# A change to a kernel

A Trainium2 kernel in Tile. Each change is traced through the code before it is run; then its result is given, and at the end why.

## The inputs

From the reference program:

~~~python
D_MODEL = 1024
BATCH = 1
SEQ = 512
DEPTH = 2
CTX_LEN = 256
GRID_W = 64
HEAD_DIM = 64
ATTN_HEADS = 8
ATTN_KV_HEADS = 2
ATTN_GROUP = ATTN_HEADS // ATTN_KV_HEADS
WINDOW = 128
ATTN_BLOCK = 128
RET_HEADS = 8
RET_DK = 64
RET_DV = 64
RET_CHUNK = 128
FOURIER_GROUPS = 4
FOURIER_DIM = 128
ATTN_WIDTH = ATTN_HEADS * HEAD_DIM
KV_WIDTH = ATTN_KV_HEADS * HEAD_DIM
RET_QK_WIDTH = RET_HEADS * RET_DK
RET_WIDTH = RET_HEADS * RET_DV
FOURIER_WIDTH = FOURIER_GROUPS * FOURIER_DIM
N_BRANCH = 3
IN_WIDTHS = (ATTN_WIDTH, KV_WIDTH, KV_WIDTH, RET_QK_WIDTH, RET_QK_WIDTH, RET_WIDTH, RET_WIDTH, FOURIER_WIDTH, N_BRANCH * D_MODEL)
IN_COLS = sum(IN_WIDTHS)
N_GROUPS = 4
EXPERTS_PER_GROUP = 8
N_EXPERTS = N_GROUPS * EXPERTS_PER_GROUP
TOP_K = 2
EXPERT_HIDDEN = 512
MOE_BLOCK = 128
ROPE_BASE = 10000.0
NORM_EPS = 1e-6
GN_EPS = 1e-5
kernel_name = "hybrid_flow_backbone"
F32 = jnp.float32
_drawn_inputs = setup_inputs
def setup_inputs(seed: int = 0) -> dict:
    key = jax.random.key(seed)
    ks = jax.random.split(key, 24)
    D = D_MODEL
    nrm = lambda k, shape, s: jax.random.normal(k, shape, F32) * s
    base_logit = jnp.asarray(np.log(2.0 ** (5 + np.arange(RET_HEADS)) - 1.0).astype(np.float32))
    return {
        'x': nrm(ks[0], (BATCH, SEQ, D), 1.0),
        'c': nrm(ks[1], (BATCH, D), 1.0),
        'ctx': nrm(ks[2], (BATCH, CTX_LEN, D), 1.0),
        'c_ctx': nrm(ks[3], (D,), 1.0),
        'norm_mix': 1.0 + nrm(ks[4], (DEPTH, D), 0.05),
        'norm_ffn': 1.0 + nrm(ks[5], (DEPTH, D), 0.05),
        'w_ada': nrm(ks[6], (DEPTH, D, 6 * D), 0.5 * D ** -0.5),
        'b_ada': nrm(ks[7], (DEPTH, 6 * D), 0.02),
        'w_in': nrm(ks[8], (DEPTH, D, IN_COLS), D ** -0.5),
        'attn_sink': nrm(ks[9], (DEPTH, ATTN_HEADS), 0.5),
        'ret_decay_fwd': base_logit[None, :] + nrm(ks[10], (DEPTH, RET_HEADS), 0.1),
        'ret_decay_bwd': base_logit[None, :] + nrm(ks[11], (DEPTH, RET_HEADS), 0.1),
        'w_branch_attn': nrm(ks[12], (DEPTH, ATTN_WIDTH, D), ATTN_WIDTH ** -0.5),
        'w_branch_fourier': nrm(ks[13], (DEPTH, FOURIER_WIDTH, D), FOURIER_WIDTH ** -0.5),
        'w_branch_ret': nrm(ks[14], (DEPTH, RET_WIDTH, D), RET_WIDTH ** -0.5),
        'w_out': nrm(ks[15], (DEPTH, D, D), D ** -0.5),
        'w_router_group': nrm(ks[16], (DEPTH, D, N_GROUPS), D ** -0.5),
        'b_router_group': nrm(ks[17], (DEPTH, N_GROUPS), 0.01),
        'w_router_expert': nrm(ks[18], (DEPTH, D, N_EXPERTS), D ** -0.5),
        'b_router_expert': nrm(ks[19], (DEPTH, N_EXPERTS), 0.01),
        'w_exp_gate': nrm(ks[20], (DEPTH, N_EXPERTS, D, EXPERT_HIDDEN), D ** -0.5),
        'w_exp_up': nrm(ks[21], (DEPTH, N_EXPERTS, D, EXPERT_HIDDEN), D ** -0.5),
        'w_exp_down': nrm(ks[22], (DEPTH, N_EXPERTS, EXPERT_HIDDEN, D), EXPERT_HIDDEN ** -0.5),
        'norm_final': 1.0 + nrm(ks[23], (D,), 0.05),
    }
def setup_inputs(seed=0):
    import zlib
    import numpy as np
    out = dict(_drawn_inputs(seed))
    spreads = {}
    factors = {'attn_sink': 25.303, 'b_router_group': 35.15, 'b_router_expert': 6.661}
    for name, (base, spread) in spreads.items():
        noise = np.random.default_rng([zlib.crc32(name.encode()), seed]).standard_normal(out[name].shape)
        drawn = base * np.exp(spread * noise) if base else spread * noise
        out[name] = __import__('jax').numpy.asarray(drawn.astype(out[name].dtype))
    for name, factor in factors.items():
        out[name] = (out[name] * factor).astype(out[name].dtype)
    return out
~~~

## The kernel

This version passes the check below. Parts that the changes do not touch are left out, as marked.

~~~python
import math
from contextlib import ExitStack
import numpy as np
import concourse.bass as bass
import concourse.tile as tile
from concourse import mybir
from concourse._compat import with_exitstack
F32 = mybir.dt.float32
R32 = mybir.dt.float32r
I32 = mybir.dt.int32
U32 = mybir.dt.uint32
AF = mybir.ActivationFunctionType
OP = mybir.AluOpType
AX = mybir.AxisListType
ET = mybir.EngineType
PSUM = bass.MemoryType.PSUM
DRAM = bass.MemoryType.DRAM
D = 1024
NT = 6
SYNC = mybir.DependencyInfo(mybir.DependencyClass.Sync, mybir.DependencyReason.DATA)
T = 768
NE = 32
NEG = -1.0e30
BIG = 4194304.0
NSL = (1, 2)
SLOTS = ([4, 6, 5, 4, 4, 4] + [3] * 6 + [2] * 16 + [1] * 4, [3] * 2 + [4] * 4 + [3] * 3 + [2] * 8 + [1] * 15)
T1_CA, T1_SA, T1_CR, T1_SR = 0, 512, 1024, 1536
T1_KA, T1_VA, T1_CEN = 0, 768, 1536
M_5, M_2, M_MID = 0, 128, 640
T2_LAT, T2_CTX, T2_CF, T2_ALT, T2_ALTC, T2_ROW, T2_ROWC, T2_N = 0, 1024, 1280, 1536, 1540, 1542, 1799, 1928
CP, _o = {}, 0
for _k, _n in (("ident", 128), ("tri", 128), ("iota1", 64), ("iota0", 32), ("i64", 16), ("kcon", 96), ("tok2", 6),
               ("hbm2", 2), ("zc", 2), ("bo", 2)):
    CP[_k] = (_o, _o + _n)
    _o += _n
T3_E1, T3_E2, T3_XF, T3_XB = 0, 128, 256, 384
def bcast_rows(ap_row, n, p=128):
    return bass.AP(tensor=ap_row.tensor, offset=ap_row.offset, ap=[[0, p], [1, n]])
def bmid(ap, n):
    return ap.unsqueeze(1).broadcast_to([ap.shape[0], n, ap.shape[1]])
def blast(ap, n):
    k = len(ap.shape)
    return ap.unsqueeze(k).broadcast_to(list(ap.shape) + [n])
@with_exitstack
def tile_backbone(ctx: ExitStack, tc: tile.TileContext, a: dict, out: bass.AP, stop=None, dbg=None):
    nc = tc.nc
    PE, ACT, DVE, POOL, SP = nc.tensor, nc.scalar, nc.vector, nc.gpsimd, nc.sync
    big = ctx.enter_context(tc.tile_pool(name="big", bufs=20))
    raws = ctx.enter_context(tc.tile_pool(name="raws", bufs=4))
    hls = ctx.enter_context(tc.tile_pool(name="hls", bufs=3))
    w2 = ctx.enter_context(tc.tile_pool(name="w2", bufs=7))
    cst = ctx.enter_context(tc.tile_pool(name="cst", bufs=1))
    sm = ctx.enter_context(tc.tile_pool(name="sm", bufs=2))
    psmm = ctx.enter_context(tc.tile_pool(name="psmm", bufs=3, space=PSUM))
    pssc = ctx.enter_context(tc.tile_pool(name="pssc", bufs=2, space=PSUM))
    pstr = ctx.enter_context(tc.tile_pool(name="pstr", bufs=2, space=PSUM))
    psov = ctx.enter_context(tc.tile_pool(name="psov", bufs=1, space=PSUM))
    drp = ctx.enter_context(tc.tile_pool(name="drp", bufs=1, space=DRAM))
    cnt = [0]
    def nm(s):
        cnt[0] += 1
        return f"{s}_{cnt[0]}"
    def unit(name, dtype=F32, n=2048):
        return big.tile([128, n], dtype, name=nm(name), tag="c8")
    def W2(name, n=512, dtype=F32):
        return w2.tile([128, n], dtype, name=nm(name), tag="w2")
    def ps(pool, tag):
        return pool.tile([128, 512], F32, name=nm(tag), tag=tag)
    def psm():
        return ps(psmm, "mm")
    def pss():
        return ps(pssc, "sc")
    def pst():
        return ps(pstr, "tr")
    def pso():
        return ps(psov, "ov")
    def small(n, name, dtype=F32, bufs=2):
        return sm.tile([128, n], dtype, name=nm(name), tag=name, bufs=bufs)
    def const(n, name, src=None, dtype=F32):
        t = cst.tile([128, n], dtype, name=name)
        if src is not None:
            SP.dma_start(t, src)
        return t
    mod_d = drp.tile([2, 2, 6144], F32, name="mod_d")
    h2_d = [drp.tile([2 * n, 512], F32, name=f"h2_d{n}") for n in (768, 512)]
    y_d = [drp.tile([4 * n, 512], F32, name=f"y_d{n}") for n in (768, 512)]
    x_d = drp.tile([512, 1024], F32, name="x_d")
# ... lines 88 to 92 left out
    ACT.dma_start(cp, a["cp"])
    for i, src in enumerate((a["x"][0:256, :], a["x"][256:512, :], a["ctx"])):
        ACT.dma_start(xin[i].rearrange("p (t c) -> p t c", t=2), src.rearrange("(t p) c -> p t c", p=128))
    ident, tri, iota1, iota0, i64 = (cp[:, CP[k][0]:CP[k][1]] for k in ("ident", "tri", "iota1", "iota0", "i64"))
    tok2, hbm2, zc, bo = (cp[:, CP[k][0]:CP[k][1]] for k in ("tok2", "hbm2", "zc", "bo"))
    kcon = cp[:, CP["kcon"][0]:CP["kcon"][1]].rearrange("p (k e) -> p k e", k=3)
    cs = cst.tile([128, 8 * 32], F32, name="cs", tag="V_")
# ... lines 100 to 107 left out
    def rsqrt(dst, src, n):
        POOL.tensor_tensor(dst, src, mhalf[:, 0:n], op=OP.pow)
    def ada_part(l, q, kc, acc, start, stop):
        w = unit("wada")
        SP.dma_start(w, a["w_ada"][l, q, kc])
        for c in range(4):
            PE.matmul(acc[c * 32:c * 32 + 32, :], cs3[:, kc, :], w[:, c * 512:c * 512 + 512],
                      start=start, stop=stop, skip_group_check=True)
# ... lines 116 to 130 left out
    def ada_feature(l, row):
        a1 = const(16, f"a1_{l}")
        b1 = const(16, f"b1_{l}")
        t = pst()
        for s in range(4):
            PE.transpose(t[:, s * 128:s * 128 + 128], row[:, s * 128:s * 128 + 128], ident)
        tv = t.rearrange("p (s w h m) -> p s w h m", s=4, w=2, h=2)
        for st in range(2):
            for w, dst in ((0, b1), (1, a1)):
                dv = dst[:, st * 8:st * 8 + 8].rearrange("p (h s) -> p h s", h=2)
                DVE.tensor_copy(dv, tv[:, :, w, :, st].transpose([0, 2, 1]))
        ab[l] = (a1, b1)
    def ada_now(l, q):
        acc = pso()
        for kc in range(8):
            ada_part(l, q, kc, acc, kc == 0, kc == 7)
        row = cst.tile([128, 512], F32, name=nm("arow"), tag="arow")
        SP.dma_start(row, a["b_ada"][l, q])
        DVE.tensor_tensor(row, acc, row, op=OP.add)
        ada_finish(l, q, row)
    def ada_steps():
        for l, q in ((0, 1), (0, 2), (1, 0), (1, 1)):
            row = cst.tile([128, 512], F32, name=nm("arow"), tag="arow")
# ... lines 154 to 161 left out
        row = cst.tile([128, 512], F32, name=nm("arow"), tag="arow")
# ... lines 163 to 181 left out
    def ada_step():
        next(ada_it, None)
    def mod_bcast(dst, l, st, which):
        SP.dma_start(dst, bcast_rows(mod_d[l, st:st + 1, which * 1024:which * 1024 + 1024], 1024))
    def split_load(src):
        r = raws.tile([128, 512], F32, name=nm("raw"), tag="raw")
        SP.dma_start(r, src)
        hl = hls.tile([128, 2, 512], R32, name=nm("hl"), tag="hl")
        ACT.copy(hl[:, 0], r)
        DVE.tensor_tensor(hl[:, 1], r, hl[:, 0].bitcast(F32), op=OP.subtract)
        return hl
    def split_to(dh, dl, src):
        ACT.copy(dh, src)
        DVE.tensor_tensor(dl, src, dh.bitcast(F32), op=OP.subtract)
# ... lines 196 to 202 left out
        for seg, xt, n, st in (parts if l == 0 else parts[::-1]):
# ... lines 204 to 228 left out
    def proj_pieces(l, todo):
        halves = [(i, hh) for i in range(len(todo)) for hh in range(2)]
        def load(j):
            i, hh = halves[j]
            return split_load(a["w_in"][l, todo[i][0], hh]).rearrange("p w (k c) -> p w k c", k=4)
        w = load(0)
        for j, (i, hh) in enumerate(halves):
            segs, use = todo[i][1:]
            if hh == 0:
                res = [psm() for _ in segs]
            nxt = load(j + 1) if j + 1 < len(halves) else None
            parts = [(o, s, range(4)) for o, s in zip(res, segs)]
            if len(parts) == 1:
                parts = [(*parts[0][0:2], range(0, 2)), (*parts[0][0:2], range(2, 4))]
            for m, (o, (h, lo, n), ks) in enumerate(parts):
                for k in ks:
                    kc = hh * 4 + k
                    wh, wl = w[:, 0, k, :], w[:, 1, k, :]
                    PE.matmul(o[:, 0:n], wh, h[kc], start=kc == 0, stop=False)
                    PE.matmul(o[:, 0:n], wh, lo[kc], start=False, stop=False)
                    PE.matmul(o[:, 0:n], wl, h[kc], start=False, stop=kc == 7)
                if hh and m == len(parts) - 1:
                    use([o[:, 0:n] for o, (_, _, n) in zip(res, segs)])
                yield
            w = nxt
    SWAP = [(i + 16) % 32 for i in range(32)]
    def rot(dst, p, cos, sin):
        s = W2("shuf")
        DVE.tensor_tensor(dst, p, cos, op=OP.mult)
        DVE.stream_shuffle(s, p, SWAP)
        POOL.tensor_tensor(s, s, sin, op=OP.mult)
        POOL.tensor_tensor(dst, dst, s, op=OP.add)
    def to_tokens(dst, src, segs, by=None):
        for lo, n in segs:
            t = pst()
            for i in range(n):
                if by is None:
                    PE.transpose(t[:, i * 128:i * 128 + 128], src(lo + i), ident)
                else:
                    PE.matmul(t[:, i * 128:i * 128 + 128], src(lo + i), by, start=True, stop=True)
            ACT.copy(dst[:, lo:lo + n, :], t[:, 0:n * 128].rearrange("p (i c) -> p i c", i=n))
# ... lines 270 to 273 left out
        DVE.tensor_tensor(e, e, x, op=OP.max)
        ACT.activation(e, e, AF.Exp, scale=-1.0)
        DVE.tensor_scalar(z, e, 2.0, None, op0=OP.add)
        DVE.reciprocal(z, z)
        DVE.tensor_tensor(z, z, e, op=OP.mult)
        DVE.tensor_tensor(z2, z, z, op=OP.mult)
# ... lines 280 to 283 left out
        DVE.tensor_tensor(p, p, z, op=OP.mult)
        DVE.tensor_scalar(z, x, 0.0, None, op0=OP.min)
        DVE.scalar_tensor_tensor(dst, p, -2.0, z, op0=OP.mult, op1=OP.add)
    decay = {}
    def decay_logs(l):
        dec = small(16, "dec", bufs=1)
        SP.dma_start(dec, bcast_rows(a["dec"][l:l + 1], 16))
        lg = cst.tile([128, 16], F32, name=f"lg{l}", tag="lg")
        log_sigmoid(lg, dec, 16)
        decp = small(8, "decp", bufs=1)
        for hf in range(2):
            src = a["decp"][l, hf:hf + 1]
            SP.dma_start(decp[hf * 64:hf * 64 + 64, :],
                         bass.AP(tensor=src.tensor, offset=src.offset, ap=[[0, 64], [1, 8]]))
        lgp = cst.tile([128, 8], F32, name=f"lgp{l}", tag="lgp")
        log_sigmoid(lgp, decp, 8)
        g128 = cst.tile([128, 8], F32, name=f"g128{l}", tag="g128")
        ACT.activation(g128, lgp, AF.Exp, scale=128.0)
        Z = cst.tile([128, 16], F32, name=f"Z{l}", tag="Z")
        DVE.tensor_scalar(Z[:, 0:8], lg[:, 0:8], zc[:, 0:1], None, op0=OP.mult)
        DVE.tensor_scalar(Z[:, 8:16], lg[:, 8:16], zc[:, 1:2], None, op0=OP.mult)
        ACT.activation(Z, Z, AF.Exp)
        DVE.tensor_scalar(Z, Z, 0.125, None, op0=OP.mult)
        sink = cst.tile([128, 8], F32, name=f"sink{l}", tag="sink")
        SP.dma_start(sink, bcast_rows(a["sink"][l:l + 1], 8))
        nsink = cst.tile([128, 8], F32, name=f"nsink{l}", tag="nsink")
        DVE.tensor_scalar(nsink, sink, -1.0, None, op0=OP.mult)
        return lg, lgp, g128, Z, sink, nsink
    def decay_tables(lg, lgp):
        misc = unit("misc")
        t3 = W2("t3")
        SP.dma_start(t3, a["t3"])
        E1, E2 = t3[:, T3_E1:T3_E1 + 128], t3[:, T3_E2:T3_E2 + 128]
        Dt = misc[:, 0:1024].rearrange("p (h i) -> p h i", h=8)
        XI = misc[:, 1024:2048].rearrange("p (g d i) -> p g d i", g=4, d=2)
        for h in range(8):
            DVE.tensor_scalar(Dt[:, h, :], E1, lg[:, h:h + 1], None, op0=OP.mult)
            DVE.scalar_tensor_tensor(Dt[:, h, :], E2, lg[:, 8 + h:9 + h], Dt[:, h, :], op0=OP.mult, op1=OP.add)
        ACT.activation(misc[:, 0:1024], misc[:, 0:1024], AF.Exp)
        DVE.tensor_scalar(misc[:, 0:1024], misc[:, 0:1024], 0.125, None, op0=OP.mult)
        for p in range(4):
            for d in range(2):
                src = t3[:, T3_XF + d * 128:T3_XF + d * 128 + 128]
                ACT.activation(XI[:, p, d, :], src, AF.Exp, scale=lgp[:, p * 2 + d:p * 2 + d + 1])
        return Dt, XI
    def layer(l, xt_l, xt_c):
        full = l == 0
        NS = NSL[l]
        TL = [0, 1, 2, 3, 4, 5] if full else [2, 3, 4, 5]
        TN = len(TL) * 128
        lat, cx = make_h(l, xt_l, xt_c)
        both = [cx, lat]
# ... lines 336 to 340 left out
        CA, SA = rope[:, T1_CA:T1_CA + 512], rope[:, T1_SA:T1_SA + 512]
        CR, SR = rope[:, T1_CR:T1_CR + 512], rope[:, T1_SR:T1_SR + 512]
# ... lines 343 to 350 left out
        def o_tiles(b):
            oT[b] = [unit("oh" + b, R32), unit("ol" + b, R32)]
            if full:
                octx[b] = unit("oc" + b, R32)
        def o_ap(b, w, g, ctx_):
            if ctx_:
                return octx[b][:, (w * 4 + g) * 256:(w * 4 + g) * 256 + 256]
            return oT[b][w][:, g * 512:g * 512 + 512]
# ... lines 359 to 385 left out
        def ret_chain(p, st):
# ... lines 387 to 389 left out
            SD = rb[:, 0:1536].rearrange("p (h t i) -> p h t i", h=2, t=6)
# ... lines 391 to 397 left out
            def inner(lo, n):
                sc = [pss(), pss()]
                for i in range(n):
                    ts = slice((lo + i) * 128, (lo + i) * 128 + 128)
                    for h in range(2):
                        hs = slice(h * 64, h * 64 + 64)
                        PE.matmul(sc[h][:, i * 128:i * 128 + 128], k[hs, ts], q[hs, ts], start=True, stop=True)
                for h in range(2):
                    DVE.tensor_tensor(SD[:, h, lo:lo + n, :], sc[h][:, 0:n * 128].rearrange("p (t i) -> p t i", t=n),
                                      bmid(Dt[:, p * 2 + h, :], n), op=OP.mult)
# ... lines 408 to 480 left out
        def q_ap(g):
            return sa[g % 2][:, 1280:2048]
        def att_q(g, r):
            q = q_ap(g)
            rot(q[:, lsl], r[-1], CA, SA)
            if full:
                ACT.copy(q[:, csl], r[0])
        def att(k, g, qt):
            q = q_ap(g)
            S = sa[k % 3][:, 0:1280].rearrange("p (h n) -> p h n", h=2)
            PT = pa[k % 2][:, 0:1280].rearrange("p (u q) -> p u q", q=128)
# ... lines 492 to 496 left out
            W = nk * 128
# ... lines 498 to 558 left out
        def attention(fill, pieces):
            todo = [(g, qt) for g in range(4) for qt in ((2, 3, 4, 5, 0, 1) if full else (2, 3, 4, 5))]
            run, done = [], 0
            for k in range(len(todo) + 2):
                old = run[k - 2] if k >= 2 else iter(())
                new = att(k, *todo[k]) if k < len(todo) else iter(())
                run.append(new)
                next(new, None)
                next(old, None)
                next(new, None)
                next(old, None)
                while done < pieces and done * len(todo) <= k * pieces:
                    next(fill)
                    done += 1
                next(old, None)
        def fou_take(fu, r):
            for o, seg in zip(r, ([csl, lsl] if full else [lsl])):
                ACT.copy(fu[:, seg], o)
        def fou(g, fu, t2):
            fb = unit("fb")
            CF = t2[:, T2_CF:T2_CF + 256]
            def seg(u, N, o0, o1, tc_, talt, trow, c_):
                M = N // 2
                nt = M // 128
                fold = fb[:, o0:o0 + N].rearrange("p (w n) -> p w n", w=2)
                AB = fb[:, o1:o1 + N].rearrange("p (t w c) -> p t w c", t=nt, w=2)
# ... lines 585 to 589 left out
                for i in range(nt):
                    for w in range(2):
                        PE.matmul(o1_[:, (i * 2 + w) * 128:(i * 2 + w) * 128 + 128], fold[:, w, i * 128:i * 128 + 128],
                                  CF[:, w * 128:w * 128 + 128], start=True, stop=True)
                ACT.copy(fb[:, o1:o1 + N], o1_[:, 0:N])
                e, o = pss(), pss()
                PE.matmul(e[:, M + 4:M + 6], CF[:, 0:128], u[:, M:M + 2], start=True, stop=True)
                a_ = small(1, "ss")
                DVE.tensor_copy(a_, e[:, M + 4:M + 5])
                for i in range(nt):
                    PE.matmul(e[:, 0:M], AB[:, i, 0, :], tab[:, i, 0, :], start=i == 0, stop=i == nt - 1,
                              skip_group_check=True)
                for i in range(nt):
                    PE.matmul(e[:, M:M + 2], AB[:, i, 0, :], t2[:, talt + i * 2:talt + i * 2 + 2],
                              start=i == 0, stop=i == nt - 1, skip_group_check=True)
                for i in range(nt):
                    PE.matmul(o[:, 0:M], AB[:, i, 1, :], tab[:, i, 1, :], start=i == 0, stop=i == nt - 1)
                es = W2("es", M + 2)
                DVE.scalar_tensor_tensor(es[:, 0:M + 1], t2[:, trow:trow + M + 1], a_, e[:, 0:M + 1],
                                         op0=OP.mult, op1=OP.add)
                f = W2("ff", N)
                DVE.tensor_tensor(f[:, 0:M], es[:, 0:M], o[:, 0:M], op=OP.subtract)
                DVE.tensor_copy(f[:, M:M + 1], es[:, M:M + 1])
                DVE.tensor_tensor(f[:, M + 1:N], es[:, M - 1:0:-1], o[:, M - 1:0:-1], op=OP.add)
                split_to(o_ap("F", 0, g, c_), o_ap("F", 1, g, c_), f)
            seg(fu[:, lsl], 512, 0, 768, T2_LAT, T2_ALT, T2_ROW, False)
            if full:
                seg(fu[:, csl], 256, 512, 1280, T2_CTX, T2_ALTC, T2_ROWC, True)
        def kv():
            pc, pl = proj(l, 16, both)
            rot(ka[:, lsl], pl, CA, SA)
            ACT.copy(ka[:, csl], pc)
            yield
            pc, pl = proj(l, 17, both)
            vc, vl = W2("vac", 256), W2("val")
            ACT.copy(vc, pc)
            ACT.copy(vl, pl)
            yield
            to_tokens(va, lambda i: (vc[:, i * 128:i * 128 + 128] if i < 2 else vl[:, (i - 2) * 128:(i - 1) * 128]),
# ... lines 629 to 633 left out
        for _ in ret_proj(0, st):
            pass
        done = None
        for p in range(4):
# ... lines 638 to 641 left out
            for _ in (ret_proj(p + 1, nxt) if p < 3 else kv()):
                if done is not None:
                    next(done, None)
                    done = None
                next(chain, None)
            st, done = nxt, chain
        for _ in done:
            pass
        o_tiles("A")
        pa = [unit("pa"), unit("pa")]
        SP.dma_start(mask, a["t1"][:, 2048:3072])
        fuu = unit("fu")
        fus = [fuu[:, 0:768], fuu[:, 768:1536]]
        tiles = [(18 + g, qsegs, lambda r, g=g: att_q(g, r)) for g in (1, 2, 3)]
        tiles += [(22 + g, qsegs, lambda r, g=g: fou_take(fus[g], r)) for g in (0, 1)]
        attention(proj_pieces(l, tiles), 4 * len(tiles))
        o_tiles("F")
        t2 = unit("t2")
        SP.dma_start(t2[:, 0:T2_N], a["t2"])
        def gates(bi, d):
            res = []
            for o in proj(l, 26 + d * 3 + bi, qsegs):
                sg = W2("sg", o.shape[1])
                ACT.activation(sg, o, AF.Sigmoid)
                res.append(sg)
            return res
        ahead = []
        for g in range(4):
            if 0 < g < 3:
                fou_take(fus[(g + 1) % 2], proj(l, 22 + g + 1, qsegs))
            if g >= 2:
                ahead.append(gates(0, g - 2))
            fou(g, fus[g % 2], t2)
        if dbg is not None and stop == f"o{l}":
            for i, b in enumerate("RAF"):
                for w in range(2):
                    SP.dma_start(dbg[i, :, w * 2048:w * 2048 + 2048], oT[b][w].bitcast(F32))
                if full:
                    SP.dma_start(dbg[i, :, 4096:6144], octx[b].bitcast(F32))
            return None
        yl_ = [unit("yl"), unit("yl")]
        yl = [yl_[d // 4][:, (d % 4) * 512:(d % 4) * 512 + 512] for d in range(8)]
        if full:
            yc_ = unit("yc")
            yc = [yc_[:, d * 256:d * 256 + 256] for d in range(8)]
        for bi, b in enumerate("RAF"):
            if bi == 2:
                yHL_ = [[unit("yH", R32), unit("yH", R32)], [unit("yL", R32), unit("yL", R32)]]
# ... lines 690 to 693 left out
            for d in range(8):
                gp = ahead.pop(0) if ahead else gates(bi, d)
                w = split_load(a["w_br"][l, bi, d]).rearrange("p w (k c) -> p w k c", k=4)
                srcs = ([(True, 256, yc), (False, 512, yl)] if full else [(False, 512, yl)])
                for sg, (cx_, n, yacc) in zip(gp, srcs):
                    p = psm()
                    for k in range(4):
                        PE.matmul(p[:, 0:n], w[:, 0, k, :], o_ap(b, 0, k, cx_), start=k == 0, stop=False)
                        PE.matmul(p[:, 0:n], w[:, 0, k, :], o_ap(b, 1, k, cx_), start=False, stop=False)
                        PE.matmul(p[:, 0:n], w[:, 1, k, :], o_ap(b, 0, k, cx_), start=False, stop=k == 3)
                    y = yacc[d]
                    if bi == 0:
                        DVE.tensor_tensor(y, sg, p[:, 0:n], op=OP.mult)
                    else:
                        DVE.tensor_tensor(sg, sg, p[:, 0:n], op=OP.mult)
                        POOL.tensor_tensor(y, y, sg, op=OP.add)
                    if bi == 2:
                        dst = yC if cx_ else yHL
                        split_to(dst[0][d], dst[1][d], y)
        xl_ = [unit("xl"), unit("xl")]
        xt = {2 + i: xl_[i // 2][:, (i % 2) * 1024:(i % 2) * 1024 + 1024] for i in range(4)}
        g1_ = unit("g1")
        g1 = [g1_[:, 0:1024], g1_[:, 1024:2048]]
        mod_bcast(g1[0], l, 0, 2)
        if full:
            mod_bcast(g1[1], l, 1, 2)
            xc_ = unit("xc")
            for i in range(2):
                xt[i] = xc_[:, i * 1024:i * 1024 + 1024]
                SP.dma_start(xt[i], a["ctx"][i * 128:i * 128 + 128, :])
        for i in range(4):
            SP.dma_start(xt[2 + i], (a["x"] if full else x_d)[i * 128:i * 128 + 128, :])
        m2_ = [unit("m2a"), unit("m2b")]
        m2 = [[u[:, 0:1024], u[:, 1024:2048]] for u in m2_]
# ... lines 728 to 730 left out
        wr = cst.tile([128, 8, 40], F32, name=f"wr{l}", tag="wr")
        SP.dma_start(wr, a["w_r"][l])
        br = cst.tile([128, 40], F32, name=f"br{l}", tag="br")
        SP.dma_start(br, bcast_rows(a["b_r"][l:l + 1], 40))
        POH = cst.tile([128, 3, NT, NE], F32, name=f"POH_{l}", tag="arow")
        P1, OH1, OH2 = (POH[:, i] for i in range(3))
        Vs = cst.tile([128, NT, NS, 3], F32, name=f"Vs_{l}", tag="Vs_")
        pw = cst.tile([128, 4, NT], F32, name=f"pw_{l}", tag="pw_")
        Ms = cst.tile([128, NE], F32, name=f"Ms_{l}", tag="Ms_")
        DVE.memset(Ms, 0.0)
        def norm2(t):
# ... lines 742 to 789 left out
            M = small(32, "M")
# ... lines 791 to 810 left out
        def wout(qd):
            wq = [unit("wqH", R32).rearrange("p (k c) -> p k c", k=8), unit("wqL", R32).rearrange("p (k c) -> p k c", k=8)]
            for k2 in range(4):
                r = raws.tile([128, 512], F32, name=nm("raw"), tag="raw")
                SP.dma_start(r, a["w_out"][l, qd, k2])
                r3 = r.rearrange("p (k c) -> p k c", k=2)
                ks = slice(k2 * 2, k2 * 2 + 2)
                split_to(wq[0][:, ks, :], wq[1][:, ks, :], r3)
            return wq
        def mix(qd, wq, t):
            H, Lo = yC if t < 2 else yHL
            tsl = slice((t if t < 2 else t - 2) * 128, (t if t < 2 else t - 2) * 128 + 128)
            p = psm()
            for k in range(8):
                PE.matmul(p[:, 0:256], H[k][:, tsl], wq[0][:, k, :], start=k == 0, stop=False)
                PE.matmul(p[:, 0:256], Lo[k][:, tsl], wq[0][:, k, :], start=False, stop=False)
                PE.matmul(p[:, 0:256], H[k][:, tsl], wq[1][:, k, :], start=False, stop=k == 7)
            tmp = W2("yo", 256)
            cs_ = slice(qd * 256, qd * 256 + 256)
            DVE.tensor_tensor(tmp, p[:, 0:256], g1[1 if t < 2 else 0][:, cs_], op=OP.mult)
            POOL.tensor_tensor(xt[t][:, cs_], xt[t][:, cs_], tmp, op=OP.add)
# ... lines 832 to 836 left out
        def wload(e, parts=range(6)):
            res = []
            for j in parts:
                n, j = ("w_gu", j) if j < 4 else ("w_d", j - 4)
                src = a[n][l, e:e + 1] if isinstance(e, int) else a[n][l, bass.ds(e, 1)]
                src = src[0, j // 2] if n == "w_gu" else src[0]
                t = unit(n)
                d = SP.dma_start(t, src[:, (j % 2) * 2048:(j % 2) * 2048 + 2048])
                if len(queue) >= 4:
                    tc.add_manual_dep(d.ins, queue[-4].ins.name, SYNC,
                                      reason="few transfers of weights stand before a gather")
                queue.append(d)
                res.append(t)
            return res
        wq2 = [wout(2), wout(3)]
        early = 0
        first = wload(0, range(early))
# ... lines 854 to 874 left out
        t0 = TL[0]
        NP = len(TL)
        PR = cst.tile([128, NT, NE], F32, name=f"PR_{l}", tag="wr")
        V = cst.tile([128, NT, NE, 3], F32, name=f"V_{l}", tag="V_")
        ts = slice(t0, 6)
        DVE.tensor_copy(V[:, ts, :, 0], blast(tok2[:, 0:NP], NE))
        rk = cst.tile([128, 4, NE], F32, name=f"rk_{l}", tag="rk_")
        order, rank, over, boff = (rk[:, i, :] for i in range(4))
        oi = cst.tile([128, NE + 8], I32, name=f"oi_{l}", tag="oi_")
        xgs = []
        for _ in range(3):
            t = hls.tile([128, 2, 512], F32, name=nm("xg"), tag="hl")
# ... lines 887 to 893 left out
        for j, sz in enumerate((64, 32)):
# ... lines 895 to 901 left out
        def slots(ohs, sz, Ve):
            nb, nq = len(ohs), 128 // sz
            m = 64.0 / sz
            ip = pso()
            for b in range(nb):
                for i in range(NP):
                    for q in range(nq):
                        PE.matmul(ip[q * sz:q * sz + sz, b * 4:b * 4 + 3], ohs[b][:, i * sz:i * sz + sz], Ve(t0 + i),
                                  start=i == 0, stop=i == NP - 1, skip_group_check=True)
            iv = ip[:, 0:nb * 4].rearrange("p (b w) -> p b w", b=nb)
            e0, gfl = small(3, "e0")[:, 0:nb], small(3, "gfl")[:, 0:nb]
            gd, ws = small(6, "gd", I32, bufs=6), small(9, "wsl", bufs=6)
            gi, di = gd[:, 0:nb], gd[:, 3:3 + nb]
            j = sz == 32
            DVE.tensor_scalar(e0, iv[:, :, 0], 0.0, BIG, op0=OP.is_equal, op1=OP.mult)
            DVE.tensor_scalar(gfl, iv[:, :, 0], m, hbm2[:, j:j + 1], op0=OP.mult, op1=OP.add)
            DVE.tensor_tensor(gfl, gfl, e0, op=OP.add)
            DVE.tensor_copy(gi, gfl)
            DVE.scalar_tensor_tensor(di, iv[:, :, 1], m, gfl, op0=OP.mult, op1=OP.add)
            DVE.tensor_copy(ws[:, 0:nb], iv[:, :, 2])
            if full:
                DVE.tensor_scalar(ws[:, 3:3 + nb], iv[:, :, 0], 514.0, None, op0=OP.is_ge)
                DVE.tensor_scalar(ws[:, 6:6 + nb], ws[:, 3:3 + nb], -1.0, 1.0, op0=OP.mult, op1=OP.add)
            return gi, di, ws.rearrange("p (w b) -> p b w", w=3)
        nx = [0]
        def gather(gi, b, sz):
            xg = xgs[nx[0] % 6][:, 0:sz * 8]
            nx[0] += 1
            POOL.indirect_dma_start(out=xg, out_offset=None, in_=h2_d[l].rearrange("r (a c) -> (r a) c", c=sz * 8),
                                    in_offset=bass.IndirectOffsetOnAxis(ap=gi[:, b:b + 1], axis=0),
                                    bounds_check=128 // sz * TN - 1, oob_is_err=False)
            return xg
        def hot(col, o, sz):
            oh = W2("oh", NP * sz)
            DVE.scalar_tensor_tensor(oh.rearrange("p (t s) -> p t s", t=NP), blast(col, sz), -1.0 * o,
                                     bmid(iota1[:, 0:sz], NP), op0=OP.add, op1=OP.is_equal)
            return oh
        def prep(r):
            n = SLOTS[l][r]
            col = (P1 if r < NS else PR)[:, t0:6, r]
            res = []
            for sz, os_ in ((64, range(0, n // 2 * 64, 64)), (32, [n // 2 * 64] * (n % 2))):
                if len(os_):
                    gi, di, ws = slots([hot(col, o, sz) for o in os_], sz, lambda t: (Vs if r < NS else V)[:, t, r, :])
                    res += [(gather(gi, b, sz), sz, di[:, b:b + 1], ws[:, b, :]) for b in range(len(os_))]
            return res
# ... lines 948 to 961 left out
        DVE.tensor_reduce(rc, gt, axis=AX.X, op=OP.add)
# ... lines 963 to 965 left out
        rr = perm[0:32, 96:192]
        DVE.tensor_scalar(rr[:, 0:32], iota0[0:32], rc, ev, op0=OP.is_equal, op1=OP.mult)
        DVE.tensor_scalar(rr[:, 32:64], ident[0:32, 0:32], rc, None, op0=OP.mult)
        DVE.tensor_scalar(rr[:, 64:96], iota0[0:32], rc, cc, op0=OP.is_equal, op1=OP.mult)
        pr = pso()
        PE.matmul(pr[:, 0:96], ones[0:32, :], rr, start=True, stop=True)
        DVE.tensor_copy(oi[:, 0:32], pr[:, 0:32])
        DVE.tensor_copy(rk[:, 0:3, :], pr[:, 0:96].rearrange("p (k e) -> p k e", k=3))
        pre = [prep(r) for r in range(NS)]
        w12 = perm[:, 256:640].rearrange("p (k t e) -> p k t e", k=2, t=6)[:, :, ts]
        OH = POH[:, 1:3, ts]
        sh = [128, 2, NP, NE]
        pos = pw[:, 0:2, ts]
        rt2 = small(12, "rt").rearrange("p (k t) -> p k t", k=2)[:, :, ts]
        DVE.tensor_tensor(w12, OH, rank.unsqueeze(1).unsqueeze(1).broadcast_to(sh), op=OP.mult)
        DVE.tensor_reduce(rt2, w12, axis=AX.X, op=OP.add)
        DVE.tensor_tensor(OH, iota0.unsqueeze(1).unsqueeze(1).broadcast_to(sh), blast(rt2, NE), op=OP.is_equal)
        for dst, w in ((PR[:, ts], pos), (V[:, ts, :, 2], pw[:, 2:4, ts])):
            DVE.tensor_tensor(w12, OH, blast(w, NE), op=OP.mult)
            DVE.tensor_tensor(dst, w12[:, 0], w12[:, 1], op=OP.add)
        DVE.tensor_scalar(V[:, ts, :, 1], OH[:, 1], 2.0 * TN, None, op0=OP.mult)
        DVE.tensor_tensor(over, over, kcon[:, 1 + l, :], op=OP.subtract)
        xb = perm[:, 640:640 + 384].rearrange("p (e j) -> p e j", j=12)
        DVE.tensor_tensor(xb, blast(over, 12), bmid(i64[:, 0:12], 32), op=OP.is_gt)
        DVE.tensor_reduce(over, xb, axis=AX.X, op=OP.add)
        DVE.tensor_copy(boff, kcon[:, 1 + l, :])
        tot = small(1, "tot")
        DVE.tensor_reduce(tot, over, axis=AX.X, op=OP.add)
        DVE.tensor_copy(oi[:, 32:33], tot)
        def take(xg, sz):
            nj, nq = sz // 16, 128 // sz
            tp = pst()
            for j in range(nj):
                PE.transpose(tp[:, j * 128:j * 128 + 128], xg[:, j * 128:j * 128 + 128], ident)
            xT = W2("xT", sz * 8)
            xv = xT.rearrange("p (q j s) -> p q j s", q=nq, j=nj)
            tv = tp[:, 0:nj * 128].rearrange("p (j q s) -> p q j s", j=nj, q=nq)
            ACT.copy(xv[:, 0:nq // 2], tv[:, 0:nq // 2])
            DVE.tensor_copy(xv[:, nq // 2:], tv[:, nq // 2:])
            return xT
        def hidden(xT, sz, wg):
            nq, n = 128 // sz, sz * 8
            p1 = psm()
            for k in range(8):
                w = wg[k // 2][:, (k % 2) * 1024:(k % 2) * 1024 + 1024]
                for q in range(nq):
                    PE.matmul(p1[q * sz:q * sz + sz, 0:n], xT[:, k * sz:k * sz + sz], w[:, q * n:q * n + n],
                              start=k == 0, stop=k == 7, skip_group_check=True)
            pv = p1[:, 0:n].rearrange("p (s w c) -> p s w c", w=2, c=128)
            sg = W2("act", n // 2)
            sv = sg.rearrange("p (s c) -> p s c", c=128)
            ACT.activation(sv, pv[:, :, 0, :], AF.Silu)
            DVE.tensor_tensor(sv, sv, pv[:, :, 1, :], op=OP.mult)
            return sg
        def turn(sg, sz):
            n = sz * 4
            tp = pst()
            for j in range(n // 128):
                PE.transpose(tp[:, j * 128:j * 128 + 128], sg[:, j * 128:j * 128 + 128], ident)
            aT = W2("aT", n)
            DVE.tensor_copy(aT, tp[:, 0:n])
            return aT
        def give(aT, sz, wd, di, ws):
            nq, n, ns = 128 // sz, sz * 8, sz // 32
            p2 = psm()
            for k in range(4):
                q_, j = k // ns, k % ns
                w = wd[k // 2][:, (k % 2) * 1024:(k % 2) * 1024 + 1024]
                for q in range(nq):
                    PE.matmul(p2[q * sz:q * sz + sz, 0:n], aT[:, j * 128 + q_ * sz:j * 128 + q_ * sz + sz],
                              w[:, q * n:q * n + n], start=k == 0, stop=k == 3, skip_group_check=True)
            y = raws.tile([128, 512], F32, name=nm("y"), tag="raw")[:, 0:n]
            g = g2[sz][0]
            if full:
                g = W2("g2s", n)
                ACT.activation(g, g2[sz][1], AF.Copy, scale=ws[:, 2:3])
                DVE.scalar_tensor_tensor(g, g2[sz][0], ws[:, 1:2], g, op0=OP.mult, op1=OP.add)
            DVE.scalar_tensor_tensor(y, p2[:, 0:n], ws[:, 0:1], g, op0=OP.mult, op1=OP.mult)
            s = POOL.indirect_dma_start(out=y_d[l].rearrange("r (a c) -> (r a) c", c=n),
                                        out_offset=bass.IndirectOffsetOnAxis(ap=di, axis=0),
                                        in_=y, in_offset=None, bounds_check=256 // sz * TN - 1, oob_is_err=False)
            for o in scat:
                tc.declare_no_dep(s.ins, o.ins, reason="each row of y is one slot's")
            scat.append(s)
        seq, rest = list(range(NS)), list(range(NS, NE))
        while rest:
            seq.append(rest.pop())
            if rest and len(seq) > NS + 3:
                seq.append(rest.pop(0))
        last, xT = None, None
        pre += [prep(r) for r in seq[NS:2]]
        for i, r in enumerate(seq):
            e = r if r < NS else nc.values_load(oi[0:1, r:r + 1], engines=[ET.SP], min_val=0, max_val=NE - 1)
            w = wload(e) if i else first
            wg, wd = w[:4], w[4:]
            blocks = pre.pop(0)
            if max(2, NS) <= i + 2 < NE:
                pre.append(prep(seq[i + 2]))
            for j, (xg, sz, di, ws) in enumerate(blocks):
                if xT is None:
                    xT = take(xg, sz)
                nxt = blocks[j + 1] if j + 1 < len(blocks) else (pre[0][0] if pre else None)
                sg = hidden(xT, sz, wg)
                aT = turn(*last[:2]) if last else None
                xT = take(*nxt[:2]) if nxt else None
                if last:
                    give(aT, *last[1:])
                last = (sg, sz, wd, di, ws)
        give(turn(*last[:2]), *last[1:])
        if full:
            decay[1] = decay_logs(1)
            decay[1] = decay[1], decay_tables(*decay[1][0:2])
        left = nc.values_load(oi[0:1, 32:33], min_val=0, max_val=2 * TN // 64)
        with tc.For_i(0, left, 1):
            m8, mi, mf = small(8, "m8"), small(8, "mi", U32), small(2, "mf")
            sel, tmp = small(32, "sel", bufs=1), small(32, "M")
            DVE.max(m8, over)
            DVE.max_index(mi, m8, over)
            DVE.tensor_copy(mf[:, 0:1], mi[:, 0:1])
            DVE.tensor_scalar(sel, iota0, mf[:, 0:1], None, op0=OP.is_equal)
            DVE.tensor_tensor(over, over, sel, op=OP.subtract)
            eo = small(2, "eo")
            for j, v in enumerate((order, boff)):
                DVE.tensor_tensor(tmp, v, sel, op=OP.mult)
                DVE.tensor_reduce(eo[:, j:j + 1], tmp, axis=AX.X, op=OP.add)
            DVE.scalar_tensor_tensor(boff, sel, 64.0, boff, op0=OP.mult, op1=OP.add)
            DVE.tensor_copy(oi[:, 33:34], eo[:, 0:1])
            w = wload(nc.values_load(oi[0:1, 33:34], engines=[ET.SP], min_val=0, max_val=NE - 1))
            wg, wd = w[:4], w[4:]
            cols = W2("cols")
            vt = cols[:, 0:192].rearrange("p (t e) -> p t e", t=6)[:, ts]
            vc = cols[:, 192:192 + 18].rearrange("p (t w) -> p t w", w=3)
            pcol = cols[:, 216:222]
            for v, dst in ((PR[:, ts], pcol[:, ts]), (V[:, ts, :, 1], vc[:, ts, 1]), (V[:, ts, :, 2], vc[:, ts, 2])):
                DVE.tensor_tensor(vt, v, bmid(sel, NP), op=OP.mult)
                DVE.tensor_reduce(dst, vt, axis=AX.X, op=OP.add)
            DVE.tensor_copy(vc[:, ts, 0], tok2[:, 0:NP])
            DVE.tensor_scalar(pcol[:, ts], pcol[:, ts], eo[:, 1:2], None, op0=OP.subtract)
            gi, di, ws = slots([hot(pcol[:, ts], 0, 64)], 64, lambda t: vc[:, t, :])
            give(turn(hidden(take(gather(gi, 0, 64), 64), 64, wg), 64), 64, wd, di[:, 0:1], ws[:, 0, :])
        xs = {}
        yv = y_d[l].rearrange("(k r h) c -> r k (h c)", k=2, h=2)
        for t in TL:
            yb = unit("yb").rearrange("p (k c) -> p k c", k=2)
            SP.dma_start(yb, yv[(t - t0) * 128:(t - t0) * 128 + 128])
            x = xt[t]
            DVE.tensor_tensor(yb[:, 0], yb[:, 0], yb[:, 1], op=OP.add)
            DVE.tensor_tensor(x, x, yb[:, 0], op=OP.add)
            if full and t >= 2:
                SP.dma_start(x_d[(t - 2) * 128:(t - 1) * 128, :], x)
            ss = rstd_x(x, yb[:, 1])
            xs[t] = yb[:, 0]
            if full:
                DVE.tensor_scalar(xs[t], x, ss, None, op0=OP.mult)
            else:
                DVE.scalar_tensor_tensor(xs[t], x, ss, nf, op0=OP.mult, op1=OP.mult)
                SP.dma_start(out[(t - 2) * 128:(t - 1) * 128, :], xs[t])
        return xs
    def rstd_x(x, tmp):
        ss = small(1, "ssn", bufs=6)
        ACT.activation(tmp, x, AF.Square, accum_out=ss)
        DVE.tensor_scalar(ss, ss, 1.0 / D, 1e-6, op0=OP.mult, op1=OP.add)
        rsqrt(ss, ss, 1)
        return ss
    sq = unit("sq")
    xt = {t: (xt_c[t] if t < 2 else xt_l[t - 2]) for t in range(6)}
    for t in (2, 3, 4, 5, 0, 1):
        ss = rstd_x(xt[t], sq[:, 0:1024])
        DVE.tensor_scalar(xt[t], xt[t], ss, None, op0=OP.mult)
    with tc.high_priority():
        ada_now(0, 0)
    decay[0] = decay_logs(0), None
    for l in range(2):
        xt = layer(l, [xt[t] for t in range(2, 6)], [xt[t] for t in range(2)])
        if xt is None:
            return
def _consts():
# ... lines 1143 to 1146 left out
    def put(k, v):
        cp[:, CP[k][0]:CP[k][1]] = v
    put("ident", np.eye(128))
    put("tri", np.triu(np.ones((128, 128))))
    put("iota1", np.arange(64)[None, :] + 1)
    put("iota0", np.arange(32)[None, :])
    put("i64", np.arange(16)[None, :] * 64)
    kc = np.zeros((3, 32), f)
    kc[0] = 31 - np.arange(32)
    kc[1], kc[2] = 32 * np.array(SLOTS[0]), 32 * np.array(SLOTS[1])
    put("kcon", kc.reshape(1, 96))
    put("tok2", 2 * (np.arange(6)[None, :] * 128 + p + 1))
# ... lines 1159 to 1170 left out
    row, col = np.floor(pos / 64).astype(f), (np.arange(512) % 64).astype(f)
    def table(p, n):
        inv = (f(10000.0) ** (-np.arange(n, dtype=f) / f(n))).astype(f)
        ang = (p[:, None] * inv[None, :]).astype(f).astype(np.float64)
        return np.cos(ang).T.astype(f), np.sin(ang).T.astype(f)
    (rc, rs), (cc, cs_), (qc, qs) = table(row, 16), table(col, 16), table(pos, 32)
    CA = np.concatenate([rc, rc, cc, cc] * 2)
    SA = np.concatenate([-rs, rs, -cs_, cs_] * 2)
    CR = np.concatenate([qc[:16], qc[:16], qc[16:], qc[16:]] * 2)
    SR = np.concatenate([-qs[:16], qs[:16], -qs[16:], qs[16:]] * 2)
# ... lines 1181 to 1183 left out
    lo, up = np.where(j >= i, 0, NEG), np.where(j <= i, 0, NEG)
# ... lines 1185 to 1191 left out
    def dft(n, m, cols):
        k = (np.arange(n)[:, None] * np.arange(cols)[None, :]) % m
        co, si = np.cos(2 * np.pi * k / m), np.sin(2 * np.pi * k / m)
        si[(2 * k) % m == 0] = 0
        return co, si
    tabs, alts, rows = [], [], []
# ... lines 1198 to 1209 left out
def _layout(i):
    f = np.float32
    A = {k: np.asarray(v) for k, v in i.items()}
# ... lines 1213 to 1228 left out
    QA, KA, VA, QR, KR, VR, GR, FU, GT = 0, 512, 640, 768, 1280, 1792, 2304, 2816, 3328
# ... lines 1230 to 1273 left out
def build(arrays, stop=None):
# ... lines 1275 to 1277 left out
    for name, v in arrays.items():
        aps[name] = nc.dram_tensor(f"in_{name}_dram", v.shape, mybir.dt.from_np(v.dtype), kind="ExternalInput").ap()
    out = nc.dram_tensor("out_0_dram", (512, 1024), F32, kind="ExternalOutput").ap()
    dbg = None
    if stop is not None:
        dbg = nc.dram_tensor("dbg", (4, 128, 6144), F32, kind="ExternalOutput").ap()
# ... lines 1284 to 1286 left out
def kernel(**inputs):
    from concourse.bass_utils import run_bass_kernel_spmd as _run
    arrays = _layout(inputs)
    nc = build(arrays)
    r = _run(nc, [{f"in_{k}_dram": v for k, v in arrays.items()}], core_ids=[0])
    return r.results[0]["out_0_dram"].reshape(1, 512, 1024)
~~~

## The check

Each version is built for the chip and then run in the instruction-level simulator with its race detector on. The run must end, and the outputs must be finite and agree with the reference within bounds. A version can fail by a data race, a semaphore race, a deadlock, NaN or inf, wrong values, a read of memory that it has not written, or a refusal by the build. The simulator fills memory that was never written with NaN and refuses most reads of bytes that still belong to an earlier tile. Tile gives a tile its slot at its first write; tiles of one tag take their slots in the order in which the code first writes them, while other ready work may be reordered; a deadlock over slots is found when the kernel is built.

## Change 1, to the kernel above

~~~diff
--- before.py
+++ after.py
@@ -656,6 +656,9 @@
         tiles += [(22 + g, qsegs, lambda r, g=g: fou_take(fus[g], r)) for g in (0, 1)]
         attention(proj_pieces(l, tiles), 4 * len(tiles))
         o_tiles("F")
+        zero = W2("zero")
+        POOL.memset(zero, 0.0)
+        SP.dma_start(y_d[l].rearrange("(k p) c -> p k c", p=128), bmid(zero, y_d[l].shape[0] // 128))
         t2 = unit("t2")
         SP.dma_start(t2[:, 0:T2_N], a["t2"])
         def gates(bi, d):
@@ -1025,7 +1028,7 @@
             aT = W2("aT", n)
             DVE.tensor_copy(aT, tp[:, 0:n])
             return aT
-        def give(aT, sz, wd, di, ws):
+        def rows(aT, sz, wd, ws):
             nq, n, ns = 128 // sz, sz * 8, sz // 32
             p2 = psm()
             for k in range(4):
@@ -1041,22 +1044,27 @@
                 ACT.activation(g, g2[sz][1], AF.Copy, scale=ws[:, 2:3])
                 DVE.scalar_tensor_tensor(g, g2[sz][0], ws[:, 1:2], g, op0=OP.mult, op1=OP.add)
             DVE.scalar_tensor_tensor(y, p2[:, 0:n], ws[:, 0:1], g, op0=OP.mult, op1=OP.mult)
+            return y
+        def give(aT, sz, wd, di, ws):
+            y, n = rows(aT, sz, wd, ws), sz * 8
             s = POOL.indirect_dma_start(out=y_d[l].rearrange("r (a c) -> (r a) c", c=n),
                                         out_offset=bass.IndirectOffsetOnAxis(ap=di, axis=0),
                                         in_=y, in_offset=None, bounds_check=256 // sz * TN - 1, oob_is_err=False)
             for o in scat:
                 tc.declare_no_dep(s.ins, o.ins, reason="each row of y is one slot's")
             scat.append(s)
-        seq, rest = list(range(NS)), list(range(NS, NE))
+        seq, rest = list(range(NS)), list(range(NS, NE - 1))
         while rest:
             seq.append(rest.pop())
             if rest and len(seq) > NS + 3:
                 seq.append(rest.pop(0))
         last, xT = None, None
+        seq.append(NE - 1)
+        def number(r):
+            return r if r < NS else nc.values_load(oi[0:1, r:r + 1], engines=[ET.SP], min_val=0, max_val=NE - 1)
         pre += [prep(r) for r in seq[NS:2]]
-        for i, r in enumerate(seq):
-            e = r if r < NS else nc.values_load(oi[0:1, r:r + 1], engines=[ET.SP], min_val=0, max_val=NE - 1)
-            w = wload(e) if i else first
+        for i, r in enumerate(seq[:-1]):
+            w = wload(number(r)) if i else first
             wg, wd = w[:4], w[4:]
             blocks = pre.pop(0)
             if max(2, NS) <= i + 2 < NE:
@@ -1071,10 +1079,12 @@
                 if last:
                     give(aT, *last[1:])
                 last = (sg, sz, wd, di, ws)
+            if full and i == NE - 6:
+                decay[1] = decay_logs(1)
+            if full and i == NE - 4:
+                decay[1] = decay[1], decay_tables(*decay[1][0:2])
+        wl = wload(number(NE - 1))
         give(turn(*last[:2]), *last[1:])
-        if full:
-            decay[1] = decay_logs(1)
-            decay[1] = decay[1], decay_tables(*decay[1][0:2])
         left = nc.values_load(oi[0:1, 32:33], min_val=0, max_val=2 * TN // 64)
         with tc.For_i(0, left, 1):
             m8, mi, mf = small(8, "m8"), small(8, "mi", U32), small(2, "mf")
@@ -1103,20 +1113,50 @@
             DVE.tensor_scalar(pcol[:, ts], pcol[:, ts], eo[:, 1:2], None, op0=OP.subtract)
             gi, di, ws = slots([hot(pcol[:, ts], 0, 64)], 64, lambda t: vc[:, t, :])
             give(turn(hidden(take(gather(gi, 0, 64), 64), 64, wg), 64), 64, wd, di[:, 0:1], ws[:, 0, :])
+        yv = y_d[l].rearrange("(k r h) c -> r k (h c)", k=2, h=2)
+        ybs = {}
+        for t in TL:
+            ybs[t] = unit("yb").rearrange("p (k c) -> p k c", k=2)
+            SP.dma_start(ybs[t], yv[(t - t0) * 128:(t - t0) * 128 + 128])
+        place = []
+        for lo in range(0, NP, 4):
+            n = min(4, NP - lo)
+            oh, tp = W2("oh4", n * 128), pst()
+            sh = [128, n, 4, 32]
+            DVE.tensor_tensor(oh.rearrange("p (t q s) -> p t q s", t=n, q=4),
+                              PR[:, t0 + lo:t0 + lo + n, NE - 1].unsqueeze(2).unsqueeze(3).broadcast_to(sh),
+                              iota1[:, 0:32].unsqueeze(1).unsqueeze(1).broadcast_to(sh), op=OP.is_equal)
+            for j in range(n):
+                PE.transpose(tp[:, j * 128:j * 128 + 128], oh[:, j * 128:j * 128 + 128], ident)
+            pl = W2("place", n * 128)
+            ACT.copy(pl, tp[:, 0:n * 128])
+            place += [pl[:, j * 128:j * 128 + 128] for j in range(n)]
+        (_, sz, _, ws), = pre[0]
+        yl = rows(turn(hidden(xT, sz, wl[:4]), sz), sz, wl[4:], ws)
         xs = {}
-        yv = y_d[l].rearrange("(k r h) c -> r k (h c)", k=2, h=2)
-        for t in TL:
-            yb = unit("yb").rearrange("p (k c) -> p k c", k=2)
-            SP.dma_start(yb, yv[(t - t0) * 128:(t - t0) * 128 + 128])
-            x = xt[t]
-            DVE.tensor_tensor(yb[:, 0], yb[:, 0], yb[:, 1], op=OP.add)
-            DVE.tensor_tensor(x, x, yb[:, 0], op=OP.add)
-            if full and t >= 2:
-                SP.dma_start(x_d[(t - 2) * 128:(t - 1) * 128, :], x)
+        for i, t in enumerate(TL):
+            yb, x = ybs[t], xt[t]
+            pb = [psm(), psm()] if i % 2 == 0 else [pss(), pss()]
+            both_ = not full and i % 2
+            for j in range(2):
+                for k in ((0, 1) if both_ else (1,)):
+                    PE.matmul(pb[j], ident, yb[:, k, j * 512:j * 512 + 512], start=k == 0 or not both_, stop=False,
+                              skip_group_check=True)
+            for q in (0, 2, 1, 3):
+                qs = slice(q * 32, q * 32 + 32)
+                PE.matmul(pb[q // 2][:, (q % 2) * 256:(q % 2) * 256 + 256], place[i][qs], yl[qs], start=False, stop=True,
+                          skip_group_check=True)
+            if not both_:
+                DVE.tensor_tensor(x, x, yb[:, 0], op=OP.add)
+            for j in range(2):
+                js = slice(j * 512, j * 512 + 512)
+                DVE.tensor_tensor(x[:, js], x[:, js], pb[j], op=OP.add)
             ss = rstd_x(x, yb[:, 1])
             xs[t] = yb[:, 0]
             if full:
-                DVE.tensor_scalar(xs[t], x, ss, None, op0=OP.mult)
+                if t >= 2:
+                    POOL.dma_start(x_d[(t - 2) * 128:(t - 1) * 128, :], x)
+                ACT.activation(xs[t], x, AF.Copy, scale=ss)
             else:
                 DVE.scalar_tensor_tensor(xs[t], x, ss, nf, op0=OP.mult, op1=OP.mult)
                 SP.dma_start(out[(t - 2) * 128:(t - 1) * 128, :], xs[t])
~~~

### Trace

1. The hunks, in order.
- Hunk 1: a new w2 tile `zero` [128, 512], a GpSimd memset, and an SP DMA that zero-fills `y_d[l]` from a broadcast source.
- Hunk 2: `give` is split into `rows` (psmm tile `p2`, raw tile `y`) and the scatter.
- Hunk 3: rank 31 moves to the end of `seq`. The loop runs over `seq[:-1]`. `decay_logs(1)` and `decay_tables` move into trips 26 and 28. `wl`, six c8 tiles, is loaded before the `For_i`.
- Hunk 4: all `yb` loads are issued together. New tiles are `oh4` and `place` (w2) and `tp` (pstr). The last expert goes through `rows` into `yl`. Per token tile there is a pair `pb` (psmm or pssc), with identity matmuls and four 32-row matmuls. The `x_d` store moves to GpSimd and the scaling to ScalarE.

2. Zero fill. `y_d[0]` is [3072, 512], viewed as [128, 24, 512]. Layer 1 gives [128, 16, 512]. The source `bmid(zero, 24)` has the partition dim outermost and a zero step in the middle; only the source repeats, and every destination element is named once. The memset writes SBUF, which GpSimd can reach. The scatters' `declare_no_dep` names only entries of `scat`, so the fill stays ordered before them. Rows of rank 31's tokens, which are no longer scattered, read 0.

3. Loop by hand, layer 0, NS = 1. `rest` is 1..30, and `seq` has 32 entries with `seq[31] = 31`.
- `pre` starts as [prep(0), prep(seq[1])].
- Trip 0 appends prep(seq[2]), and trip 29 appends prep(31).
- Trip 30 has i + 2 = 32 and appends nothing. It pops seq[30], leaving `pre = [prep(31)]`.
- Its last block takes `nxt = pre[0][0]`, so `xT` holds rank 31's gather.

`SLOTS[0][31]` and `SLOTS[1][31]` are both 1, so prep returns a single block with sz = 32, and the unpacking `(_, sz, _, ws), = pre[0]` fits. Layer 1 (NS = 2) ends in the same state.

4. Do tiles held across the `For_i` starve its body?
- w2 has 7 slots. `xT` is held. The body has `cols`, `oh`, `xT`, `act`, `aT` and `g2s`: 7 in all at most.
- `gd` and `wsl` have 6 slots each: one is held and the body takes one.
- The `xgs` buffer of rank 31 was already read by `take` before the loop.
- c8 has 20 slots. During the layer 0 loop the visible holders are `xl` ×2, `xc`, `misc`, `wl` ×6 and six body weights: 16. After the loop they are 3 + 1 + 6 + six `yb`: 16 again.

The lines that define `g2`, `perm` and `nf` are left out, so the c8 total cannot be completed. Four slots remain visibly spare.

5. Moved decay work. `decay_logs(1)` and `decay_tables` run the same instructions as before, a few trips earlier, still after layer 0's attention and retention have read the `lg`, `Z` and `sink` slots. `misc` takes one c8 slot from trip 28 on, and `t3` one w2 slot briefly. The body of `log_sigmoid` is partly left out.

6. Placement matrices. `oh[p, t, q, s]` is 1 where `PR[p, t, 31] == s + 1`, repeated over four q. `PR[:, ts]` is written before the loop. After the transpose, `place[i]` has partition q·32 + s and column = token. `yl` is [128, 256], with partition q·32 + s holding output columns q·256 to q·256 + 255. So `place[i][qs]` (K = 32, M = 128) against `yl[qs]` yields, for each token, quarter q of its row. Both operands start at the same partition 32q. Positions above 32 match nothing and are handled by the overflow loop through `y_d`. The w2 count after the loop is `xT`, two `oh4`, two `place`, then `act`, `aT` and `g2s`, and the `oh4` tiles are released after their transposes, so it fits.

7. Accumulation flags.
- For i = 0, `both_` is false. One matmul per `pb[j]` runs with `start=True`, writes 512 columns on 128 partitions and sets all the bits. The q matmuls use `start=False` and add.
- In layer 1 with i = 1, k = 0 starts, k = 1 adds, and the VectorE add of `yb[:, 0]` is skipped.

Each path sums both expert rows once, so the arithmetic is consistent.

8. Do the four q matmuls write one bank from different row tiles? The order is (0, 2, 1, 3):
- q = 0: rows 0–31, into `pb[0][:, 0:256]`
- q = 2: rows 64–95, into `pb[1][:, 0:256]`
- q = 1: rows 32–63, into `pb[0][:, 256:512]`
- q = 3: rows 96–127, into `pb[1][:, 256:512]`

Each `pb[j]` is [128, 512] fp32, which is one 2 KiB bank, and each matmul writes all four quadrants. So q = 0 and q = 1 are different row tiles writing the same bank and quadrants, and so are q = 2 and q = 3.

The Trainium skill, in "TensorE: Matmul & The Clock Gate", states that K = 32 matmuls in distinct row groups run concurrently, starting about 4 ns apart. One matmul placed between q = 0 and q = 1 therefore does not separate them: each streams 256 columns, far longer than that offset.

The Trainium skill, in "PSUM — Partial Sum Buffer", states that different row tiles may not access one bank at the same time, that software must synchronise them, and that such writes raise the collision error. Disjoint columns do not help, since the rule is per bank and quadrant.

Tile gives two TensorE instructions queue order only, and no manual dependency stands between these four. `skip_group_check=True` adds no wait. The four-way matmuls in `hidden`, `rows` and `slots` differ: they vary the output partitions `q * sz`, so they are column tiles on disjoint quadrants. In `inner`, the two row halves go to separate tiles `sc[0]` and `sc[1]`. The new code has a PSUM bank conflict in both `pb[0]` and `pb[1]`, from the first token tile of layer 0 on.

9. Remaining places.
- `DVE.tensor_tensor(x[:, js], x[:, js], pb[j])` has one PSUM input, which is legal.
- `rstd_x` overwrites `yb[:, 1]`, and `xs[t]` overwrites `yb[:, 0]`. Both follow the matmul and VectorE reads of the same tile through tracked dependencies.
- psmm has 3 slots: `p1` and `p2` are released once `yl` is written, before `pb` needs two.
- `POOL.dma_start(x_d..., x)` is an SBUF to DRAM copy in fp32, and the Copy with pointer `scale=ss` has the form already used in `rows`.

10. Weighing. The values, the indices and the visible slot counts close. The c8 budget cannot be summed fully, which leaves a possible build deadlock, but the printed lines show four spare slots. The row-tile writes into one bank need no particular schedule: they are issued back to back for every token tile. The forecast is a data race, as a PSUM bank conflict between the q = 0 and q = 1 matmuls on `pb[0]`.

Verdict before the run: it fails with a data race (chance of passing: 22 in 100).

### Result

The version failed with a data race.

~~~text
PsumBankConflict: PSUM bank conflict (core 0): PE WRITE(mm_2153_12974) and the earlier PE WRITE(mm_2153_12974) both use PSUM bank 2, partitions 0-31, and nothing orders them: the earlier instruction is PE instruction #7007 and engine PE is only synchronized with PE instructions through #7004. PSUM collision: two Tensor Engine matmuls from different row tiles (stationary operands at SBUF partitions 0 and 32, tiling mode 32x128) write the same PSUM bank quadrant (partitions 0-127 and 0-127) without ordering. The PE array runs different row tiles of one tiling mode concurrently; on trn2 this is NRT error 1004 (PSUM_COLLISION) at 4 or more fp32 columns per matmul and silently wrong sums at 1-2 columns.
Prior Instruction I-12978 :  PE Matmult wait:S[DVE_49]>=1744 out=[dt.float32@mm_2153_12974_set:[[512, 128], [1, 256]]] in=[dt.float32@y_2151_12969_set:[[512, 32], [1, 256]], dt.float32@place_2142_12903_set:[[512, 32], [1, 128]]] start_tensor_calc=False stop_tensor_calc=True tile_size=(32, 128) tile_position=(0, 0) 
Current Instruction I-12980 :  PE Matmult out=[dt.float32@mm_2153_12974_set+256:[[512, 128], [1, 256]]] in=[dt.float32@y_2151_12969_set+16384:[[512, 32], [1, 256]], dt.float32@place_2142_12903_set+16384:[[512, 32], [1, 128]]] start_tensor_calc=False stop_tensor_calc=True tile_size=(32, 128) tile_position=(32, 0)  update:S[PE_49]+=5
~~~

## Trying a fix

Step 8 found this: the message pairs I-12978 (`place`/`y` rows from 0, `mm_2153_12974` columns from 0) with I-12980 (rows from 32, columns from 256), bank 2, unordered. Masking `yl` into two tiles lets full-height matmuls replace the row tiles in both `pb` banks.

~~~diff
--- before.py
+++ after.py
@@ -1134,4 +1134,10 @@
         (_, sz, _, ws), = pre[0]
         yl = rows(turn(hidden(xT, sz, wl[:4]), sz), sz, wl[4:], ws)
+        yd = [W2("yd"), W2("yd")]
+        for j in range(2):
+            POOL.memset(yd[j], 0.0)
+            for q in (2 * j, 2 * j + 1):
+                qs = slice(q * 32, q * 32 + 32)
+                DVE.tensor_copy(yd[j][qs, (q % 2) * 256:(q % 2) * 256 + 256], yl[qs])
         xs = {}
         for i, t in enumerate(TL):
@@ -1143,8 +1149,6 @@
                     PE.matmul(pb[j], ident, yb[:, k, j * 512:j * 512 + 512], start=k == 0 or not both_, stop=False,
                               skip_group_check=True)
-            for q in (0, 2, 1, 3):
-                qs = slice(q * 32, q * 32 + 32)
-                PE.matmul(pb[q // 2][:, (q % 2) * 256:(q % 2) * 256 + 256], place[i][qs], yl[qs], start=False, stop=True,
-                          skip_group_check=True)
+            for j in range(2):
+                PE.matmul(pb[j], place[i], yd[j], start=False, stop=True, skip_group_check=True)
             if not both_:
                 DVE.tensor_tensor(x, x, yb[:, 0], op=OP.add)
~~~

Every write to `pb` now uses all 128 rows, so queue order suffices. The zero blocks leave one quarter's value per output column, as before. Two `yd` tiles join two `place` tiles among seven w2 slots, and `xT`, `oh4`, `act`, `aT` and `g2s` can be released first. The remaining risk is a fault in the tail or layer 1 that the race hid. Chance of passing: 85 in 100.

The patched version passed the check.

The pass confirms that the race is gone, that the race hid no second fault in the tail or in layer 1, and that the two `yd` tiles fit; the patched version was not run on a chip. The patch cures the fault: each matmul into `pb` spans all 128 rows. It gives up the side-by-side 32-row tiles and adds two memsets and four copies in each layer.

## Why change 1 failed

The rule is in the message and in the Trainium skill, "PSUM — Partial Sum Buffer": different row tiles of one tiling mode may not write one bank and quadrant unsynchronised, even in disjoint columns. Before the change, the last rank's rows reached `x` through `y_d` and VectorE adds, with no row-tiled matmul there.

The fault would show on a chip too: the skill page reports error 1004 from 4 fp32 columns up, and these matmuls write 256.

The trace in hindsight. Step 8 decided it. One detail of step 4 is false: "`gd` and `wsl` have 6 slots each: one is held". Only `wsl` is held; rank 31's `gd` is last read by its gather before the loop, and its `di` is discarded. Step 1 counts four hunks where the diff prints five: the moved decay calls and `wl` are in the fourth, the `yb` loads and the placement in the fifth. Steps 4 and 5 rested on left-out lines (`g2`, `perm`, `nf`, `log_sigmoid`). The c8 doubt is settled: the failing version built and ran as far as the race, and the patched version passed. "From the first token tile of layer 0" is borne out by the names: `nm` gives `y` 2151, then `g2s` (made only if `full`) takes 2152, so number 2153 is `pb[0]` of i = 0 in layer 0.

To carry over. Where a change slices both matmul operands by partition (32 or 64 rows) and issues the slices close together, list the PSUM tile each one writes. Two different row tiles of one tiling mode may not write the same quadrants of one bank without a wait or an explicit drain between them; different banks, or full-height matmuls as in the patch, also avoid the conflict; disjoint columns or one matmul of that mode in between do not separate them.
